# A change to a kernel

A Trainium2 kernel in Tile. Each change is traced through the code before it is run; then its result is given, and at the end why.

## The inputs

From the reference program:

~~~python
D_MODEL = 1024
BATCH = 1
SEQ = 512
DEPTH = 1
H_A = 8
DQK_A = D_MODEL // 16
DV_A = D_MODEL // 8
QK_A = H_A * DQK_A
V_A = H_A * DV_A
CHUNK = 64
CONV_K = 4
H_B = 8
HD_B = D_MODEL // 8
W_B = H_B * HD_B
QBLK = 128
D_FF = 4 * D_MODEL
EPS = 1e-6
IN_SIZES = (QK_A, QK_A, V_A, V_A, H_A, H_A, W_B, W_B, W_B, D_MODEL, D_MODEL)
IN_COLS = sum(IN_SIZES)
kernel_name = "hybrid_mlstm_stickbreaking_block"
_drawn_inputs = setup_inputs
def setup_inputs(seed: int = 0) -> dict:
    key = jax.random.key(seed)
    ks = jax.random.split(key, 15)
    n = jax.random.normal
    f32 = jnp.float32
    x = n(ks[0], (BATCH, SEQ, D_MODEL), f32)
    norm_mix_g = 1.0 + 0.1 * n(ks[1], (DEPTH, D_MODEL), f32)
    w_in = n(ks[2], (DEPTH, D_MODEL, IN_COLS), f32) * D_MODEL ** -0.5
    b_if = jnp.concatenate([0.5 * n(ks[3], (DEPTH, H_A), f32),
                            3.0 + 0.5 * n(ks[4], (DEPTH, H_A), f32)], axis=-1)
    b_gate = 0.02 * n(ks[5], (DEPTH, 2 * D_MODEL), f32)
    conv_w = n(ks[6], (DEPTH, CONV_K, 2 * QK_A), f32) * CONV_K ** -0.5
    mlstm_norm_g = 1.0 + 0.1 * n(ks[7], (DEPTH, V_A), f32)
    sb_q_norm_g = 1.0 + 0.1 * n(ks[8], (DEPTH, HD_B), f32)
    sb_k_norm_g = 1.0 + 0.1 * n(ks[9], (DEPTH, HD_B), f32)
    w_out = n(ks[10], (DEPTH, D_MODEL, D_MODEL), f32) * D_MODEL ** -0.5
    norm_mlp_g = 1.0 + 0.1 * n(ks[11], (DEPTH, D_MODEL), f32)
    w_up = n(ks[12], (DEPTH, D_MODEL, D_FF), f32) * D_MODEL ** -0.5
    w_down = n(ks[13], (DEPTH, D_FF, D_MODEL), f32) * D_FF ** -0.5
    return {"x": x, "norm_mix_g": norm_mix_g, "w_in": w_in, "b_if": b_if, "b_gate": b_gate,
            "conv_w": conv_w, "mlstm_norm_g": mlstm_norm_g, "sb_q_norm_g": sb_q_norm_g,
            "sb_k_norm_g": sb_k_norm_g, "w_out": w_out, "norm_mlp_g": norm_mlp_g,
            "w_up": w_up, "w_down": w_down}
def setup_inputs(seed=0):
    import zlib
    import numpy as np
    out = dict(_drawn_inputs(seed))
    spreads = {}
    factors = {'b_gate': 8.0, 'sb_q_norm_g': 3.372, 'sb_k_norm_g': 3.151}
    for name, (base, spread) in spreads.items():
        noise = np.random.default_rng([zlib.crc32(name.encode()), seed]).standard_normal(out[name].shape)
        drawn = base * np.exp(spread * noise) if base else spread * noise
        out[name] = __import__('jax').numpy.asarray(drawn.astype(out[name].dtype))
    for name, factor in factors.items():
        out[name] = (out[name] * factor).astype(out[name].dtype)
    return out
~~~

## The kernel

This version passes the check below.

~~~python
from contextlib import ExitStack
import concourse.bass as bass
import concourse.tile as tile
from concourse import mybir
from concourse.masks import make_identity
from concourse._compat import with_exitstack
F32 = mybir.dt.float32
F32R = mybir.dt.float32r
AF = mybir.ActivationFunctionType
ALU = mybir.AluOpType
AX = mybir.AxisListType
PSUM = bass.MemoryType.PSUM
DRAM = bass.MemoryType.DRAM
P = 128
S = 512
D = 1024
NT = S // P
NK = D // P
EPS = 1e-6
BIG = float(2.0 ** 100)
SEG = ((0, 0, 512), (1, 512, 384), (3, 896, 128), (2, 1024, 256))
OFF = {j: o for j, o, _ in SEG}
LIN = 1280
AHEAD = 1500
AHEAD2 = 100
URGENT = 4000
NWARM = 5
HT = 256
PRODUCTS = {1: ("A11", "X", "B11", "x"), 2: ("A12", "Z", "B21", "x"), 5: ("S1", "X", "B12", "z"),
            3: ("S4", "Y", "B22", "z"), 6: ("S2", "X", "B22", "y"), 7: ("S3", "Y", "B12", "y"),
            4: ("A22", "X", "B21", "y")}
ORDER_W = (1, 2, 5, 3, 6, 7, 4)
TARGET = {2: ((0, 0), 1), 5: ((1, 1), 1), 3: ((0, 1), 1), 6: ((0, 1), -1), 7: ((1, 1), -1), 4: ((1, 0), 1)}
SIGN_1 = {(0, 1): -1, (1, 1): -1, (1, 0): 1}
ROWS = {"A11": (0, 0), "A12": (0, 1), "A22": (1, 1), "S1": (1, 1), "S4": (0, 1), "S2": (0, 0), "S3": (1, 0)}
DONE = {2: (0, 0), 6: (0, 1), 7: (1, 1), 4: (1, 0)}
C_QA, C_KA, C_VA, C_OA, C_I, C_F = 0, 512, 1024, 2048, 3072, 3080
C_QB, C_KB, C_VB, C_GA, C_GB = 3088, 4112, 5136, 6160, 7184
ORDER = ("qka0 r0 r1 qkb0 m0 r2 m1 r3 T0 qkb1 m2 m3 n0 vb0 s0 T1 s1 oa0 s2 s3 qka1 ga0 r4 r5 va1 m4 r6 m5 r7 qkb2 m6 m7 "
         "n4 T2 qkb3 vb1 s4 s5 T3 gb0 s6 s7 x0 oa1 ga1 gb1").split()
@with_exitstack
def block_kernel(ctx: ExitStack, tc: tile.TileContext, x, norm_mix_g, w_in, b_if, b_gate, conv_w, mlstm_norm_g,
                 sb_q_norm_g, sb_k_norm_g, w_out, norm_mlp_g, w_up, w_down, out):
    nc = tc.nc
    act, dve, pool, pe = nc.scalar, nc.vector, nc.gpsimd, nc.tensor
    cst = ctx.enter_context(tc.tile_pool(name="cst", bufs=1))
    big = ctx.enter_context(tc.tile_pool(name="big", bufs=1))
    wp = ctx.enter_context(tc.tile_pool(name="wp", bufs=4))
    r4 = ctx.enter_context(tc.tile_pool(name="r4", bufs=12))
    sm = ctx.enter_context(tc.tile_pool(name="sm", bufs=2))
    ps_proj = ctx.enter_context(tc.tile_pool(name="ps_proj", bufs=4, space=PSUM))
    ps_a = ctx.enter_context(tc.tile_pool(name="ps_a", bufs=4, space=PSUM))
    dram = ctx.enter_context(tc.tile_pool(name="dram", bufs=1, space=DRAM))
    def f5(name):
        return ah_.tile([P, LIN], F32, tag="f5", name=name, bufs=3)
    def bank(name):
        return ps_a.tile([P, S], F32, tag="pa", name=name)
    def half_square(name):
        b = [bank(f"{name}{i}") for i in range(3)]
        return [(b[0], 0, 512), (b[1], 512, 512), (b[2], 1024, 256)]
    def part(banks, o, n):
        b, c, _ = banks[o // S]
        return b[:, o - c:o - c + n]
    def r5(name):
        return ah_.tile([P, LIN], F32R, tag="r5", name=name, bufs=4)
    def t2(tag, bufs, name):
        return at.tile([P, S], F32, tag=tag, name=name, bufs=bufs)
    last, load_pool, staged = {}, [(wp, "raw", 2)], []
    def stage(k2, srcs, name, ahead=None, pool_raw=None):
        with tc.high_priority(offset=AHEAD if ahead is None else ahead):
            p, tag, bufs = load_pool[len(staged) % len(load_pool)] if pool_raw is None else (pool_raw, "raw", 2)
            staged.append(name)
            raw = p.tile([P, 2, 512], F32, tag=tag, name=f"raw_{name}{k2}", bufs=bufs)
            for c, ap in srcs:
                n = ap.shape[-1]
                last["load"] = nc.sync.dma_start(out=raw[:, :, c:c + n],
                                                 in_=ap.rearrange("(kk p) n -> p kk n", p=P)).ins
            hi = wp.tile([P, 2, 512], F32R, tag="whi", name=f"whi_{name}{k2}")
            lo = wp.tile([P, 2, 512], F32R, tag="wlo", name=f"wlo_{name}{k2}")
            act.copy(hi, raw)
            dve.tensor_sub(lo, raw, hi.bitcast(F32))
        return hi, lo
    def mm3(o, ah, al, bh, bl, start, stop, **kw):
        pe.matmul(o, ah, bh, start=start, stop=False, **kw)
        pe.matmul(o, ah, bl, start=False, stop=False, **kw)
        pe.matmul(o, al, bh, start=False, stop=stop, **kw)
    def chunk(name, src, transposed, lhs=None, staged=None, evac=None, gen=False):
        acc = []
        def one(o, k, wh, wl):
            kk, sl = k % 2, slice(o * P, (o + 1) * P)
            st, sp = k == 0, k == NK - 1
            if transposed:
                mm3(acc[o], wh[:, kk, sl], wl[:, kk, sl], hT[0][:, k, :], hT[1][:, k, :], st, sp)
            else:
                ah, al = (hT[0][:, k, sl], hT[1][:, k, sl]) if lhs is None else lhs(k, sl)
                mm3(acc[o], ah, al, wh[:, kk, :], wl[:, kk, :], st, sp)
        def new(o):
            acc.append(ps_proj.tile([P, S], F32, tag="pp", name=f"pp_{name}{o}"))
        if evac is not None:
            w = staged or [stage(k2, src(k2), name) for k2 in range(4)]
            def each():
                for o in range(4):
                    new(o)
                    for k in range(NK):
                        one(o, k, *w[k // 2])
                    evac(o, acc[o])
                    yield
            if gen:
                return each()
            list(each())
        else:
            for o in range(4):
                new(o)
            for k2 in range(4):
                w = stage(k2, src(k2), name)
                for k in (2 * k2, 2 * k2 + 1):
                    for o in range(4):
                        one(o, k, *w)
        return acc
    def in_cols(*parts):
        def src(k2):
            c, got = 0, []
            for c0, n in parts:
                got.append((c, w_in[0, k2 * 256:(k2 + 1) * 256, c0:c0 + n]))
                c += n
            return got
        return src
    def rows2(w, r0, c0):
        return lambda k2: [(0, w[0, r0 + k2 * 256:r0 + (k2 + 1) * 256, c0:c0 + 512])]
    def split(dst, val):
        act.copy(dst[:, 0, :], val)
        return dve.tensor_sub(dst[:, 1, :], val, dst[:, 0, :].bitcast(F32)).ins
    first = ExitStack()
    xp = first.enter_context(tc.tile_pool(name="xp", bufs=1, side="right"))
    cv = first.enter_context(tc.tile_pool(name="cv", bufs=1, side="right"))
    tc.keep_in_program_order(act.preload_act_table_set("sqrt_and_others"))
    warm = xp.tile([P, S], F32R, name="warm")
    dve.memset(warm[:, :].bitcast(F32), 0.0)
    gx = xp.tile([1, D], F32, name="gx")
    nc.sync.dma_start(out=gx, in_=norm_mix_g[0:1, :])
    xs, va0_src, va0_w = [], in_cols((C_VA, 512)), []
    eps = cst.tile([P, 1], F32, name="eps")
    pool.memset(eps, EPS)
    one1 = xp.tile([1, P], F32, name="one1")
    pool.memset(one1, 1.0)
    ident = cst.tile([P, P], F32, name="ident")
    make_identity(nc, ident)
    NV = 66
    vec_r = xp.tile([NV, P], F32, name="vec_r")
    for r0, n, ap in ((0, 8, mlstm_norm_g[0].rearrange("(k p) -> k p", p=P)),
                      (8, 16, b_gate[0].rearrange("(k p) -> k p", p=P)),
                      (24, 32, conv_w[0].rearrange("j (k p) -> (j k) p", p=P)),
                      (56, 1, sb_q_norm_g), (57, 1, sb_k_norm_g),
                      (58, 8, norm_mlp_g[0].rearrange("(k p) -> k p", p=P))):
        nc.gpsimd.dma_start(out=vec_r[r0:r0 + n, :], in_=ap)
    bif = cst.tile([64, 1], F32, name="bif")
    nc.gpsimd.dma_start(out=bif[0:8, :], in_=b_if[0, 0:8].rearrange("(p o) -> p o", o=1))
    nc.gpsimd.dma_start(out=bif[32:40, :], in_=b_if[0, 8:16].rearrange("(p o) -> p o", o=1))
    vec = cst.tile([P, NV], F32, name="vec")
    def col(i):
        return vec[:, i:i + 1]
    pw = bank("pw")
    for i in range(NWARM):
        pe.matmul(pw, warm[:, :P], warm, start=True, stop=True)
    gps = [ps_proj.tile([P, S], F32, tag="pp", name=f"gps{i}") for i in range(2)]
    for i in range(2):
        pe.matmul(gps[i], one1, gx[:, i * S:(i + 1) * S], start=True, stop=True)
    hT = [big.tile([P, NK, S], F32R, tag=f"hT{i}", name=f"hT{i}") for i in range(2)]
    for t in range(NT):
        xt = xp.tile([P, D], F32, name=f"x_{t}")
        nc.sync.dma_start(out=xt, in_=x[0, t * P:(t + 1) * P, :])
        xs.append(xt)
        va0_w.append(stage(t, va0_src(t), "va0", 0, xp if t < 2 else None))
    def norm_rows(t):
        jk = xp.tile([P, D], F32, tag="nx", name=f"jk{t}", bufs=3)
        r = sm.tile([P, 1], F32, tag="r1", name=f"r{t}")
        act.activation(jk, xs[t], AF.Square, accum_out=r)
        act.activation(r, r, AF.Sqrt, scale=1.0 / D, bias=eps)
        dve.reciprocal(r, r)
        xn = xp.tile([P, D], F32, tag="nx", name=f"xn{t}", bufs=3)
        for g in range(2):
            c = slice(g * S, (g + 1) * S)
            dve.scalar_tensor_tensor(xn[:, c], xs[t][:, c], r, gps[g], ALU.mult, ALU.mult)
            pt = bank(f"pt{t}{g}")
            for i in range(4):
                k = 4 * g + i
                pe.transpose(pt[:, i * P:(i + 1) * P], xn[:, k * P:(k + 1) * P], ident)
            p3 = pt[:, :].rearrange("p (k n) -> p k n", k=4)
            hi = hT[0][:, 4 * g:4 * g + 4, t * P:(t + 1) * P]
            act.copy(hi, p3)
            dve.tensor_sub(hT[1][:, 4 * g:4 * g + 4, t * P:(t + 1) * P], p3, hi.bitcast(F32))
    zer8 = cst.tile([8, 1], F32, name="zer8")
    pool.memset(zer8, 0.0)
    def gate_weights():
        wg = r4.tile([P, 2, S], F32R, tag="r4", name="wg")[:, :, :].rearrange("p w (k n) -> p (w k) n", k=4)
        pool.memset(wg.bitcast(F32), 0.0)
        for i in range(2):
            w, c = wr[:, :, 8 * i:8 * i + 8], slice(32 * i, 32 * i + 8)
            dve.tensor_copy(wg[:, :, c], w)
            dve.tensor_sub(wg[:, :, 64 + 32 * i:72 + 32 * i], w, wg[:, :, c].bitcast(F32))
        return wg
    def gates(wg):
        pg = bank("pg")
        for k in range(NK):
            for i in range(2):
                pe.matmul(pg, wg[:, k, :], hT[i][:, k, :], start=(k + i == 0), stop=(k + i == NK))
        ir = cv.tile([8, S], F32, name="ir")
        fr = cv.tile([8, S], F32, name="fr")
        for d, p0 in ((ir, 0), (fr, 32)):
            dve.tensor_scalar_add(d, pg[p0:p0 + 8, :], bif[p0:p0 + 8, :])
            dve.tensor_add(d, pg[p0 + 64:p0 + 72, :], d)
        tc.keep_in_program_order(act.preload_act_table_set("natural_log_exp_and_others"))
        e = cv.tile([8, S], F32, name="ge")
        act.activation(e, fr, AF.Abs)
        act.activation(e, e, AF.Exp, scale=-1.0)
        act.activation(e, e, AF.Ln, bias=1.0)
        lf = cv.tile([8, S], F32, name="lf")
        dve.scalar_tensor_tensor(lf, fr, 0.0, e, ALU.min, ALU.subtract)
        m = cv.tile([8, S], F32, name="m")
        dve.tensor_tensor_scan(m, lf, ir, 0.0, ALU.add, ALU.max)
        cr = cv.tile([8, LIN], F32, name="cr")
        cm = cv.tile([8, LIN], F32, name="cm")
        pc = bank("pc")
        ci = cv.tile([8, S], F32, name="ci")
        for j, o, n in SEG:
            t0 = P * j
            dve.tensor_tensor_scan(cr[:, o:o + n], lf[:, t0:], zer8[:, 0:1].to_broadcast([8, n]), 0.0,
                                   ALU.add, ALU.min)
            dve.tensor_sub(cm[:, o:o + n], cr[:, o:o + n], m[:, t0:])
        rows = dram.tile([8, LIN], F32, name="rows")
        nc.gpsimd.dma_start(out=rows, in_=cm)
        for j, o, n in SEG:
            t0 = P * j
            dve.tensor_sub(ci[:, t0:t0 + P], ir[:, t0:t0 + P], cr[:, o:o + P])
            pe.transpose(pc[:, 8 * j:8 * j + 8], ci[:, t0:t0 + P], ident[:8, :8])
        cc = cst.tile([P, 4, 8], F32, name="cc")
        dve.tensor_copy(cc, pc[:, :32].rearrange("p (j h) -> p j h", j=4))
        em = cst.tile([8, S], F32, name="em")
        dve.tensor_scalar(em, m, -1.0, 41.0, ALU.mult, ALU.min)
        act.activation(em, em, AF.Exp)
        return cc, rows, em
    v0, v1 = [], []
    def v_evac(got, name):
        def evac(o, acc):
            v = r4.tile([P, 2, S], F32R, tag="r4", name=f"{name}{o}")
            split(v, acc)
            got.append(v)
        return evac
    norm_rows(0)
    norm_rows(1)
    wr = cv.tile([P, NK, 16], F32, name="wg_r")
    nc.sync.dma_start(out=wr, in_=w_in[0, :, C_I:C_I + 16].rearrange("(k p) n -> p k n", p=P))
    va0 = chunk("va0", None, False, staged=va0_w, evac=v_evac(v0, "va0"), gen=True)
    next(va0)
    norm_rows(2)
    next(va0)
    norm_rows(3)
    wg = gate_weights()
    next(va0)
    cc, rows, em = gates(wg)
    next(va0)
    pv = bank("pv")
    pe.transpose(pv[:, :NV], vec_r, ident[:NV, :NV])
    dve.tensor_copy(vec, pv[:, :NV])
    dve.tensor_scalar_mul(vec[:, 56:57], vec[:, 56:57], float(P) ** -0.5)
    first.close()
    oh = cst.tile([P, 8, 8], F32, name="oh")
    pool.memset(oh, 0.0)
    for h in range(8):
        pool.memset(oh[:, h, h:h + 1], 1.0)
    oh_r = cst.tile([P, 8, 8], F32R, name="oh_r")
    pool.tensor_copy(oh_r, oh)
    def qka(i):
        accs = chunk(f"qka{i}", in_cols((C_QA + 256 * i, 256), (C_KA + 256 * i, 256)), True)
        with tc.high_priority(offset=AHEAD):
            xc = [t2("nat", 4, f"xc{i}{o}") for o in range(4)]
            for o, a in enumerate(accs):
                taken = act.copy(xc[o], a).ins
        y = [t2("sy", 8, f"cy{i}{o}") for o in range(4)]
        def tap(o, j):
            return col(24 + (0, 4)[o // 2] + 2 * i + o % 2 + 8 * (3 - j))
        for o in range(4):
            act.activation(y[o], xc[o], AF.Copy, scale=tap(o, 0))
        for j in range(1, 4):
            for o in range(4):
                dve.scalar_tensor_tensor(y[o][:, j:], xc[o][:, :S - j], tap(o, j), y[o][:, j:], ALU.mult, ALU.add)
        for o in range(4):
            last_sig = act.activation(xc[o], y[o], AF.Sigmoid).ins
        for o in range(4):
            dve.tensor_mul(y[o], y[o], xc[o])
        qh, ql, kk = [], [], []
        for o in range(2):
            q = r4.tile([P, 2, S], F32R, tag="r4", name=f"qh{i}{o}")
            k = r4.tile([P, 2, S], F32R, tag="r4", name=f"kk{i}{o}")
            l = r4.tile([P, 2, S], F32R, tag="r4", name=f"ql{i}{o}")
            for w, (a, b) in enumerate(((L, H), (H, L))):
                act.copy(q[a, w, :], y[o][a, :])
                dve.tensor_copy(q[b, w, :], y[o][a, :])
                pool.memset(l[b, w, :].bitcast(F32), 0.0)
                dve.tensor_sub(l[a, w, :], y[o][a, :], q[a, w, :].bitcast(F32))
                act.copy(k[a, w, :], y[2 + o][a, :])
                dve.tensor_sub(k[b, w, :], y[2 + o][a, :], k[a, w, :].bitcast(F32))
            qh.append(q)
            ql.append(l)
            kk.append(k)
        return qh, ql, kk, last_sig, taken
    L, H = slice(0, 64), slice(64, P)
    yq = [big.tile([P, 4, S], F32, tag=f"ya{c}", name=f"yq{c}") for c in range(2)]
    ya = [yq[h // 4][:, h % 4, :] for h in range(8)]
    def decay(h, after=None):
        rb = f5(f"rb{h}")
        nc.gpsimd.dma_start(out=rb, in_=rows[h:h + 1, :].partition_broadcast(P))
        for j, o, n in SEG:
            pool.affine_select(out=rb[:, o:o + P], in_=rb[:, o:o + P], pattern=[[1, P]], compare_op=ALU.is_ge,
                               fill=-BIG, base=0, channel_multiplier=-1)
        with ExitStack() as es:
            if after is not None:
                es.enter_context(tc.issue_after(after))
            for j, o, n in SEG:
                act.activation(rb[:, o:o + n], rb[:, o:o + n], AF.Exp, bias=cc[:, j, h:h + 1])
        return rb
    def mlstm_head(h, qk, v, rb):
        qh, ql, kk = qk[:3]
        pr, i = h // 2 % 2, h % 2
        z = half_square(f"za{h}_")
        for j, o, n in SEG:
            jl = slice(j * P, (j + 1) * P)
            pe.matmul(part(z, o, n), kk[pr][:, i, jl], qh[pr][:, i, j * P:], start=(j != 3), stop=False,
                      skip_group_check=True)
            pe.matmul(part(z, o, n), kk[pr][:, i, jl], ql[pr][:, i, j * P:], start=False, stop=True,
                      skip_group_check=True)
        ph, pl = r5(f"ph{h}"), r5(f"pl{h}")
        for b, c, n in z:
            e = slice(c, c + n)
            dve.scalar_tensor_tensor(rb[:, e], b[:, :n], 0.125, rb[:, e], ALU.mult, ALU.mult)
        for e in (slice(0, 512), slice(512, LIN)):
            act.copy(ph[:, e], rb[:, e])
            dve.tensor_sub(pl[:, e], rb[:, e], ph[:, e].bitcast(F32))
        s = t2("sy", 8, f"s{h}")
        pool.tensor_copy(s[:, :P], rb[:, :P])
        pool.tensor_tensor(s[:, P:], rb[:, P:S], rb[:, OFF[1]:OFF[1] + 384], ALU.add)
        pool.tensor_tensor(s[:, 256:], s[:, 256:], rb[:, OFF[2]:OFF[2] + 256], ALU.add)
        pool.tensor_tensor(s[:, 384:], s[:, 384:], rb[:, OFF[3]:OFF[3] + 128], ALU.add)
        pn = bank(f"pn{h}")
        c = slice((h % 4) * P, (h % 4 + 1) * P)
        for j, o, n in sorted(SEG):
            mm3(pn[:, j * P:], v[j][:, 0, c], v[j][:, 1, c], ph[:, o:o + n], pl[:, o:o + n], j == 0, j == 3,
                skip_group_check=True)
        act.copy(ya[h], pn)
        return s
    def mlstm_norm(h0, ssum):
        pd = bank(f"pd{h0}")
        for i in range(4):
            t = r5(f"dh{h0 + i}")[:, :D].rearrange("p (w n) -> p w n", w=2)
            split(t, ssum[i])
            for w in range(2):
                pe.matmul(pd[:8, :], oh_r[:, h0 + i, :], t[:, w, :], start=(i + w == 0), stop=(i + w == 4))
        dd = at.tile([8, S], F32, tag="dd", name=f"dd{h0}", bufs=1)
        act.activation(dd, pd[:8, :], AF.Abs)
        dve.tensor_max(dd, dd, em)
        dve.scalar_tensor_tensor(dd, dd, EPS, dd, ALU.mult, ALU.mult)
        pq = bank(f"pq{h0}")
        for i in range(4):
            sq = t2("jk", 1, f"sq{h0 + i}")
            act.activation(sq, ya[h0 + i], AF.Square)
            t = r5(f"sh{h0 + i}")[:, :D].rearrange("p (w n) -> p w n", w=2)
            split(t, sq)
            for w in range(2):
                pe.matmul(pq[:8, :], oh_r[:, h0 + i, :], t[:, w, :], start=(i + w == 0), stop=(i + w == 4))
        dve.scalar_tensor_tensor(dd, pq[:8, :], 1.0 / P, dd, ALU.mult, ALU.add)
        dve.tensor_scalar_max(dd, dd, float(2.0 ** -116))
        rd_, rr = (dram.tile([4, S], F32, name=f"{n}{h0}") for n in ("rd", "rr"))
        dq = at.tile([P, 16], F32, tag="dq", name=f"dq{h0}")
        nc.sync.dma_start(out=rd_, in_=dd[h0:h0 + 4, :])
        nc.sync.dma_start(out=dq, in_=rd_.rearrange("h (a b) -> (h a) b", b=16))
        act.activation(dq, dq, AF.Sqrt)
        dve.reciprocal(dq, dq)
        nc.sync.dma_start(out=rr.rearrange("h (a b) -> (h a) b", b=16), in_=dq)
        for i in range(4):
            rt = t2("g", 2, f"rt{h0 + i}")
            nc.sync.dma_start(out=rt, in_=rr[i:i + 1, :].partition_broadcast(P))
            dve.scalar_tensor_tensor(ya[h0 + i], ya[h0 + i], col(h0 + i), rt, ALU.mult, ALU.mult)
    def qkb(p):
        acc = chunk(f"qkb{p}", in_cols((C_QB + 256 * p, 256), (C_KB + 256 * p, 256)), False)
        nat, r = [], sm.tile([P, 4, 4], F32, tag="ssq", name=f"ssq{p}")
        for t in range(NT):
            n = t2("nat", 4, f"nat{p}{t}")
            with tc.high_priority(offset=AHEAD):
                act.copy(n, acc[t])
            jk = t2("jk", 1, f"njk{p}{t}")
            act.activation(jk, n, AF.Square)
            dve.tensor_reduce(r[:, t, :], jk[:, :].rearrange("p (s d) -> p s d", s=4), AX.X, ALU.add)
            nat.append(n)
        act.activation(r, r, AF.Sqrt, scale=1.0 / P, bias=eps)
        dve.reciprocal(r, r)
        rq = at.tile([P, 2, 4, 2], F32, tag="rq", name=f"rq{p}", bufs=3)
        dve.tensor_copy(rq[:, 0], r[:, :, 0:2])
        dve.tensor_scalar_mul(rq[:, 1], r[:, :, 0:2], -1.0)
        for t in range(NT):
            for s in (2, 3):
                n = nat[t][:, s * P:(s + 1) * P]
                dve.tensor_scalar_mul(n, n, r[:, t, s:s + 1])
        return nat, rq
    def sb_transpose(nat, s, g, name):
        pt = bank(f"pt_{name}")
        for t in range(NT):
            pe.transpose(pt[:, t * P:(t + 1) * P], nat[t][:, s * P:(s + 1) * P], ident)
        q = r4.tile([P, 2, S], F32R, tag="r4", name=name)
        act.activation(q[:, 0, :], pt, AF.Copy, scale=col(g))
        dve.scalar_tensor_tensor(q[:, 1, :], pt, col(g), q[:, 0, :].bitcast(F32), ALU.mult, ALU.subtract)
        return q
    def pair_T(nat, p):
        nat, rq = nat
        return [[sb_transpose(nat, 2 * w + i, 56 + w, f"{'qk'[w]}T{2 * p + i}") for w in range(2)] + [rq]
                for i in range(2)]
    def sb_head(h, q, k, rq, v):
        z = half_square(f"zb{h}_")
        for j, o, n in SEG:
            il = slice((3 - j) * P, (4 - j) * P)
            mm3(part(z, o, n), q[:, 0, il], q[:, 1, il], k[:, 0, :n], k[:, 1, :n], j != 3, True,
                skip_group_check=True)
        b, r = f5(f"b{h}"), f5(f"r{h}")
        for j, o, n in SEG:
            for w, d in ((1, r), (0, b)):
                act.activation(d[:, o:o + n], part(z, o, n), AF.Sigmoid, scale=rq[:, w, 3 - j, h % 2:h % 2 + 1])
        for j, o, n in SEG:
            d = slice(o + n - P, o + n)
            pool.affine_select(out=b[:, d], in_=b[:, d], pattern=[[-1, P]], compare_op=ALU.is_gt, fill=0.0, base=0,
                               channel_multiplier=1)
        for j, o, n in SEG:
            kr = r[:, o:o + n][:, ::-1]
            dve.tensor_tensor_scan(kr, kr, msk[:, S - n:][:, ::-1], 1.0, ALU.mult, ALU.max)
        dve.tensor_mul(b[:, :LIN - 1], b[:, :LIN - 1], r[:, 1:LIN])
        zt = half_square(f"zt{h}_")
        for j, o, n in SEG:
            for i in range(j, 4):
                oi = OFF[3 - i] + P * j
                pe.transpose(part(zt, o + P * (i - j), P), b[:, oi:oi + P], ident)
        ah, al = r5(f"ah{h}"), r5(f"al{h}")
        for zz, c, n in zt:
            e = slice(c, c + n)
            act.copy(ah[:, e], zz[:, :n])
            dve.tensor_sub(al[:, e], zz[:, :n], ah[:, e].bitcast(F32))
        po = bank(f"po{h}")
        c = slice((h % 4) * P, (h % 4 + 1) * P)
        for j, o, n in sorted(SEG):
            mm3(po[:, j * P:], v[j][:, 0, c], v[j][:, 1, c], ah[:, o:o + n], al[:, o:o + n], j == 0, j == 3,
                skip_group_check=True)
        yb = t2("sy", 8, f"yb{h}")
        act.copy(yb, po)
        return yb
    def v_chunk(name, c0, got):
        ev = v_evac(got, name)
        accs = chunk(name, in_cols((c0, 512)), False)
        with tc.high_priority(offset=AHEAD2):
            for o, a in enumerate(accs):
                ev(o, a)
        return got
    def gate(name, c0, bias0, use):
        for o, a in enumerate(chunk(name, in_cols((c0, 512)), True)):
            g = t2("g", 2, f"g_{name}{o}")
            if bias0 is None:
                act.activation(g, a, AF.Sigmoid)
            else:
                act.activation(g, a, AF.Sigmoid, bias=col(bias0 + o))
            use(o, g)
    def a_gate(i, name, c0, bias0):
        gate(f"{name}{i}", c0 + 512 * i, None if bias0 is None else bias0 + 4 * i,
             lambda o, g: dve.tensor_mul(ya[4 * i + o], ya[4 * i + o], g))
    def b_gate_(i, yb):
        def use(o, g):
            h = 4 * i + o
            dve.tensor_mul(g, g, yb[o])
            dve.tensor_add(ya[h], ya[h], g)
            t = r4.tile([P, 2, S], F32R, tag="r4", name=f"y{h}")
            split(t, ya[h])
            y.append(t)
        gate(f"gb{i}", C_GB + 512 * i, 16 + 4 * i, use)
    def r4_pair(name):
        return tuple(r4.tile([P, 4, HT], F32R, tag="r4", name=f"{name}{w}") for w in "hl")
    def rows_split(A, name, val, *sl):
        hi, lo = A[name]
        act.copy(hi[:, *sl], val)
        dve.tensor_sub(lo[:, *sl], val, hi[:, *sl].bitcast(F32))
    def rows_rest(A, q, a21, a22, *sl):
        p = {n: q(*ROWS[n])[:, *sl] for n in ROWS}
        dve.tensor_sub(p["S1"], a21, a22)
        rows_split(A, "S1", p["S1"], *sl)
        dve.tensor_sub(p["S3"], p["A11"], a21)
        dve.tensor_sub(p["S2"], p["S1"], p["A11"])
        dve.tensor_add(p["S4"], p["A12"], p["S2"])
        for n in ("S4", "S2", "S3"):
            rows_split(A, n, p[n], *sl)
    late, heads = ExitStack(), ExitStack()
    at = late.enter_context(tc.tile_pool(name="at", bufs=1, reuse_waits="tile"))
    ah_ = heads.enter_context(tc.tile_pool(name="ah", bufs=1, side="right", reuse_waits="tile"))
    msk = at.tile([P, S], F32, name="msk")
    pool.memset(msk, 0.0)
    pool.memset(msk[:, 384:], 1.0)
    pool.affine_select(out=msk[:, 384:], in_=msk[:, 384:], pattern=[[1, P]], compare_op=ALU.is_ge, fill=0.0, base=0,
                       channel_multiplier=-1)
    y, yb, vb = [], [None] * 8, [[], []]
    got = {}
    def step(n):
        kind, i = n[:-1], int(n[-1])
        if n == "qkb1":
            load_pool[:] = [(wp, "raw", 2), (at, "raw", 1), (wp, "raw", 2)]
        if kind == "qka":
            got[n] = qka(i)
        elif kind == "r":
            got[n] = decay(i, got["qka1"][3] if i > 3 else got["qka0"][4])
        elif kind == "m":
            got[n] = mlstm_head(i, got[f"qka{i // 4}"], (v0, v1)[i // 4], got[f"r{i}"])
        elif kind == "n":
            mlstm_norm(i, [got[f"m{h}"] for h in range(i, i + 4)])
        elif kind == "va":
            v_chunk("va1", C_VA + 512, v1)
        elif kind == "vb":
            v_chunk(n, C_VB + 512 * i, vb[i])
        elif kind == "qkb":
            got[n] = qkb(i)
        elif kind == "T":
            got[n] = pair_T(got[f"qkb{i}"], i)
        elif kind == "s":
            yb[i] = sb_head(i, *got[f"T{i // 2}"][i % 2], vb[i // 4])
        elif kind == "oa":
            a_gate(i, "oa", C_OA, None)
        elif kind == "ga":
            a_gate(i, "ga", C_GA, 8)
        else:
            b_gate_(i, yb[4 * i:4 * i + 4])
    for n in ORDER[:ORDER.index("x0")]:
        step(n)
    heads.close()
    rd = ctx.enter_context(tc.tile_pool(name="rd", bufs=1, side="right", reuse_waits="tile"))
    def residual(p, ts):
        for t in ts:
            acc_t.append(p.tile([P, D], F32, name=f"acc{t}"))
            nc.gpsimd.dma_start(out=acc_t[t], in_=x[0, t * P:(t + 1) * P, :])
    acc_t = []
    residual(rd, (0, 1))
    for n in ORDER[ORDER.index("x0") + 1:]:
        step(n)
    late.close()
    mp = ctx.enter_context(tc.tile_pool(name="mp", bufs=1, reuse_waits="tile"))
    load_pool[:] = [(rd, "rawd", 8)]
    residual(mp, (2, 3))
    h2a = [big.tile([P, 4, 4, HT], F32R, tag=f"hT{i}", name=f"h2{i}") for i in range(2)]
    H2 = {n: (h2a[i // 2][:, 2 * (i % 2)], h2a[i // 2][:, 2 * (i % 2) + 1]) if i < 4 else
          tuple(mp.tile([P, 4, HT], F32R, name=f"h2{n}{w}") for w in "hl") for i, n in enumerate(ROWS)}
    def weights(w, r0, c0):
        def src(q, j):
            r, c = int(q[1]) - 1, int(q[2]) - 1
            return w[0, r0 + r * S + j * 256:r0 + r * S + (j + 1) * 256, c0 + c * S:c0 + (c + 1) * S].rearrange(
                "(kk p) n -> p kk n", p=P)
        return src
    def parts(n, t, own=False):
        hi, lo = (r4.tile([P, 2, S], F32R, tag="r4", name=f"w{w}_{n}") if own else
                  wp.tile([P, 2, S], F32R, tag=f"w{w}", name=f"w{w}_{n}") for w in ("hi", "lo"))
        act.copy(hi, t)
        dve.tensor_sub(lo, t, hi.bitcast(F32))
        return hi, lo
    def first_loads(name, src):
        buf = {}
        with tc.high_priority(offset=AHEAD), tc.issue_after(last["load"]):
            for b, n in (("X", "B11"), ("Z", "B21"), ("Y", "B22")):
                for j in range(2):
                    pool_, tag, bufs = (wp, "raw", 2) if b == "Z" else (rd, "rawd", 8)
                    buf[b, j] = pool_.tile([P, 2, S], F32, tag=tag, name=f"raw_{b}{name}{j}", bufs=bufs)
                    last["load"] = nc.sync.dma_start(out=buf[b, j], in_=src(n, j)).ins
        return buf
    def wino(name, src, A, rows, emit, psum, buf=None, w1=None):
        sums = {}
        if buf is None:
            buf = first_loads(name, src)
        for n in ORDER_W:
            a, b, more, to = PRODUCTS[n]
            with tc.high_priority(offset=AHEAD):
                if n > 3:
                    for j in range(2):
                        pool.dma_start(out=buf[b, j], in_=src(more, j), accum_op=ALU.add)
                w = w1 if n == 1 and w1 else [parts(f"p{n}{name}{j}", buf[b, j]) for j in range(2)]
            start = to not in sums
            if start:
                sums[to] = [psum(f"{to}{name}{t}") for t in range(2)]
            hi_a, lo_a = A[a]
            for t in range(2):
                for p in range(4):
                    (hi, lo), kk = w[p // 2], p % 2
                    if rows:
                        sl = slice(t * P, (t + 1) * P)
                        mm3(sums[to][t], hi_a[:, p, sl], lo_a[:, p, sl], hi[:, kk, :], lo[:, kk, :],
                            start and p == 0, p == 3, skip_group_check=True)
                    else:
                        for o in range(2):
                            sl = slice((2 * t + o) * P, (2 * t + o + 1) * P)
                            mm3(sums[to][t][:, o * HT:(o + 1) * HT], hi[:, kk, sl], lo[:, kk, sl], hi_a[:, p, :],
                                lo_a[:, p, :], start and p == 0 and o == 0, p == 3, skip_group_check=True)
            for t in range(2):
                with tc.high_priority(offset=URGENT):
                    emit(n, t, sums[to][t])
            yield n
    def pp(name):
        return ps_proj.tile([P, S], F32, tag="pp", name=f"pp_{name}")
    def quad(r, c, t):
        return acc_t[2 * r + t][:, c * S:(c + 1) * S]
    s1 = [mp.tile([P, S], F32, name=f"s1{t}") for t in range(2)]
    def add(o, val, sign):
        (dve.tensor_add if sign > 0 else dve.tensor_sub)(o, o, val)
    def wo_chunk(half):
        c = slice(half * S, (half + 1) * S)
        def evac(t, a):
            with tc.high_priority(offset=URGENT):
                dve.tensor_add(acc_t[t][:, c], acc_t[t][:, c], a)
                act.activation(s1[t % 2], acc_t[t][:, c], AF.Square, accum_out=ssq[:, t, half:half + 1])
        return chunk(f"wo{half}", lambda k2: [(0, w_out[0, k2 * 256:(k2 + 1) * 256, c])], False,
                     lambda k, sl: (y[k][:, 0, sl], y[k][:, 1, sl]), evac=evac, gen=True)
    ssq = mp.tile([P, NT, 2], F32, name="ssq")
    hq = [big.tile([P, 4, S], F32, tag=f"ya{c}", name=f"hq{c}") for c in range(2)]
    def h_quad(r, c):
        return hq[c][:, :, r * HT:(r + 1) * HT]
    gain = [mp.tile([P, S], F32, tag=f"s1u{c}", name=f"gain{c}") for c in range(2)]
    for c in range(2):
        nc.gpsimd.dma_start(out=gain[c], in_=norm_mlp_g[0:1, c * S:(c + 1) * S].partition_broadcast(P))
    def h2_rows(t):
        ss = sm.tile([P, 1], F32, tag="r1", name=f"ss{t}")
        dve.tensor_add(ss, ssq[:, t, 0:1], ssq[:, t, 1:2])
        act.activation(ss, ss, AF.Sqrt, scale=1.0 / D, bias=eps)
        dve.reciprocal(ss, ss)
        xh = rd.tile([P, D], F32, tag="rawd", name=f"xh{t}", bufs=8)
        pt, sl = [], (slice(None), slice(t % 2 * P, t % 2 * P + P))
        for c in range(2):
            cs = slice(c * S, (c + 1) * S)
            dve.scalar_tensor_tensor(xh[:, cs], acc_t[t][:, cs], ss, gain[c], ALU.mult, ALU.mult)
            p = bank(f"p2_{t}{c}")
            for k in range(4):
                pe.transpose(p[:, k * P:(k + 1) * P], xh[:, (4 * c + k) * P:(4 * c + k + 1) * P], ident)
            pt.append(p[:, :].rearrange("p (k n) -> p k n", k=4))
        if t < 2:
            for c in range(2):
                rows_split(H2, f"A1{c + 1}", pt[c], *sl)
                act.copy(h_quad(0, c)[:, *sl], pt[c])
        else:
            a21 = h_quad(1, 0)[:, *sl]
            act.copy(a21, pt[0])
            rows_rest(H2, h_quad, a21, pt[1], *sl)
            rows_split(H2, "A22", pt[1], *sl)
    list(wo_chunk(0))
    buf0 = first_loads("up0", weights(w_up, 0, 0))
    with tc.high_priority(offset=AHEAD):
        w0 = [parts(f"p1up0{j}", buf0["X", j], True) for j in range(2)]
    for t, _ in enumerate(wo_chunk(1)):
        with tc.high_priority(offset=URGENT):
            h2_rows(t)
    s1u = [mp.tile([P, S], F32, tag=f"s1u{t}", name=f"s1u{t}") for t in range(2)]
    def up(g):
        uq = [big.tile([P, 4, S], F32, tag=f"ya{c}", name=f"uq{g}{c}") for c in range(2)]
        U = {n: r4_pair(f"u{n}{g}") for n in ROWS}
        def q(r, c):
            return uq[c][:, :, r * HT:(r + 1) * HT]
        def emit(n, t, p):
            part_ = slice(2 * t, 2 * t + 2)
            p = p[:, :].rearrange("p (o n) -> p o n", o=2)
            def h(r, c):
                return q(r, c)[:, part_, :]
            first_ = s1u[t][:, :].rearrange("p (o n) -> p o n", o=2)
            if n == 1:
                act.copy(first_, p)
            elif n == 2:
                act.activation(h(0, 0), p, AF.Relu)
            elif n == 5:
                dve.tensor_sub(h(1, 1), p, first_)
            elif n == 3:
                dve.tensor_sub(h(0, 1), p, first_)
            elif n == 6:
                dve.tensor_sub(h(0, 1), h(0, 1), p)
            elif n == 7:
                dve.tensor_sub(h(1, 1), h(1, 1), p)
            else:
                dve.tensor_add(h(1, 0), first_, p)
            if n in DONE:
                r, c = DONE[n]
                if n != 2:
                    dve.tensor_scalar_max(h(r, c), h(r, c), 0.0)
                act.activation(h(r, c), h(r, c), AF.Square)
                if n != 4:
                    rows_split(U, f"A{r + 1}{c + 1}", h(r, c), part_)
                else:
                    rows_rest(U, q, h(1, 0), h(1, 1), part_)
        return U, wino(f"up{g}", weights(w_up, 0, g * D), H2, False, emit, pp,
                       *((buf0, w0) if g == 0 else ()))
    def down(g, U):
        left = [TARGET[n][0] for n in ORDER_W if n != 1]
        def emit(n, t, p):
            if n == 1:
                if g == 0:
                    act.copy(s1[t], p)
                else:
                    add(s1[t], p, 1)
                if g == 3:
                    for q, sign in SIGN_1.items():
                        add(quad(*q, t), s1[t], sign)
                return
            q, sign = TARGET[n]
            if t == 0:
                left.pop(0)
            add(quad(*q, t), p, sign)
            if g == 3 and q not in left:
                r0, c0 = (2 * q[0] + t) * P, q[1] * S
                nc.sync.dma_start(out=out[0, r0:r0 + P, c0:c0 + S], in_=quad(*q, t))
        return wino(f"dn{g}", weights(w_down, g * D, 0), U, True, emit, bank)
    U, each = up(0)
    list(each)
    for g in range(4):
        each = down(g, U)
        U, ahead = up(g + 1) if g < 3 else (None, None)
        for e in {0: "du" * 7, 1: "du" * 7, 2: "uu" + "du" * 5 + "dd", 3: "d" * 7}[g]:
            next(each if e == "d" else ahead)
_INS = ["x", "norm_mix_g", "w_in", "b_if", "b_gate", "conv_w", "mlstm_norm_g", "sb_q_norm_g", "sb_k_norm_g",
        "w_out", "norm_mlp_g", "w_up", "w_down"]
_OUTS = [((1, 512, 1024), "float32")]
def kernel(**inputs):
    import numpy as _np
    import concourse.bacc as _bacc
    import concourse.tile as _tile
    from concourse import mybir as _mybir
    from concourse.bass_utils import run_bass_kernel_spmd as _run
    nc = _bacc.Bacc("TRN2", target_bir_lowering=False, num_devices=1, dynamic_dma_scratch_size=4096)
    arrays, args = {}, []
    for name in _INS:
        a = _np.ascontiguousarray(inputs[name])
        arrays[f"in_{name}_dram"] = a
        args.append(nc.dram_tensor(f"in_{name}_dram", a.shape, _mybir.dt.from_np(a.dtype), kind="ExternalInput").ap())
    for i, (shape, dtype) in enumerate(_OUTS):
        dt = _mybir.dt.from_np(_np.dtype(dtype))
        args.append(nc.dram_tensor(f"out_{i}_dram", shape, dt, kind="ExternalOutput").ap())
    with _tile.TileContext(nc, schedule_with_timeline_sim=True) as tc:
        block_kernel(tc, *args)
    r = _run(nc, [arrays], core_ids=[0])
    return r.results[0]["out_0_dram"]
~~~

## The check

Each version is built for the chip and then run in the instruction-level simulator with its race detector on. The run must end, and the outputs must be finite and agree with the reference within bounds. A version can fail by a data race, a semaphore race, a deadlock, NaN or inf, wrong values, a read of memory that it has not written, or a refusal by the build. The simulator fills memory that was never written with NaN and refuses most reads of bytes that still belong to an earlier tile. Tile gives a tile its slot at its first write; tiles of one tag take their slots in the order in which the code first writes them, while other ready work may be reordered; a deadlock over slots is found when the kernel is built.

## Change 1, to the kernel above

~~~diff
--- before.py
+++ after.py
@@ -36,8 +36,8 @@
 DONE = {2: (0, 0), 6: (0, 1), 7: (1, 1), 4: (1, 0)}
 C_QA, C_KA, C_VA, C_OA, C_I, C_F = 0, 512, 1024, 2048, 3072, 3080
 C_QB, C_KB, C_VB, C_GA, C_GB = 3088, 4112, 5136, 6160, 7184
-ORDER = ("qka0 r0 r1 qkb0 m0 r2 m1 r3 T0 qkb1 m2 m3 n0 vb0 s0 T1 s1 oa0 s2 s3 qka1 ga0 r4 r5 va1 m4 r6 m5 r7 qkb2 m6 m7 "
-         "n4 T2 qkb3 vb1 s4 s5 T3 gb0 s6 s7 x0 oa1 ga1 gb1").split()
+ORDER = ("qka0 r0 r1 qkb0 m0 r2 m1 r3 T0 qkb1 m2 m3 n0 vb0 s0 T1 s1 oa0 s2 s3 qka1 r4 r5 va1 m4 r6 m5 r7 qkb2 m6 "
+         "m7 n4 T2 qkb3 vb1 s4 s5 T3 oa1 S0 s6 s7 x0 G0 gb0 gb1").split()
 @with_exitstack
 def block_kernel(ctx: ExitStack, tc: tile.TileContext, x, norm_mix_g, w_in, b_if, b_gate, conv_w, mlstm_norm_g,
                  sb_q_norm_g, sb_k_norm_g, w_out, norm_mlp_g, w_up, w_down, out):
@@ -491,63 +491,6 @@
         dve.tensor_add(p["S4"], p["A12"], p["S2"])
         for n in ("S4", "S2", "S3"):
             rows_split(A, n, p[n], *sl)
-    late, heads = ExitStack(), ExitStack()
-    at = late.enter_context(tc.tile_pool(name="at", bufs=1, reuse_waits="tile"))
-    ah_ = heads.enter_context(tc.tile_pool(name="ah", bufs=1, side="right", reuse_waits="tile"))
-    msk = at.tile([P, S], F32, name="msk")
-    pool.memset(msk, 0.0)
-    pool.memset(msk[:, 384:], 1.0)
-    pool.affine_select(out=msk[:, 384:], in_=msk[:, 384:], pattern=[[1, P]], compare_op=ALU.is_ge, fill=0.0, base=0,
-                       channel_multiplier=-1)
-    y, yb, vb = [], [None] * 8, [[], []]
-    got = {}
-    def step(n):
-        kind, i = n[:-1], int(n[-1])
-        if n == "qkb1":
-            load_pool[:] = [(wp, "raw", 2), (at, "raw", 1), (wp, "raw", 2)]
-        if kind == "qka":
-            got[n] = qka(i)
-        elif kind == "r":
-            got[n] = decay(i, got["qka1"][3] if i > 3 else got["qka0"][4])
-        elif kind == "m":
-            got[n] = mlstm_head(i, got[f"qka{i // 4}"], (v0, v1)[i // 4], got[f"r{i}"])
-        elif kind == "n":
-            mlstm_norm(i, [got[f"m{h}"] for h in range(i, i + 4)])
-        elif kind == "va":
-            v_chunk("va1", C_VA + 512, v1)
-        elif kind == "vb":
-            v_chunk(n, C_VB + 512 * i, vb[i])
-        elif kind == "qkb":
-            got[n] = qkb(i)
-        elif kind == "T":
-            got[n] = pair_T(got[f"qkb{i}"], i)
-        elif kind == "s":
-            yb[i] = sb_head(i, *got[f"T{i // 2}"][i % 2], vb[i // 4])
-        elif kind == "oa":
-            a_gate(i, "oa", C_OA, None)
-        elif kind == "ga":
-            a_gate(i, "ga", C_GA, 8)
-        else:
-            b_gate_(i, yb[4 * i:4 * i + 4])
-    for n in ORDER[:ORDER.index("x0")]:
-        step(n)
-    heads.close()
-    rd = ctx.enter_context(tc.tile_pool(name="rd", bufs=1, side="right", reuse_waits="tile"))
-    def residual(p, ts):
-        for t in ts:
-            acc_t.append(p.tile([P, D], F32, name=f"acc{t}"))
-            nc.gpsimd.dma_start(out=acc_t[t], in_=x[0, t * P:(t + 1) * P, :])
-    acc_t = []
-    residual(rd, (0, 1))
-    for n in ORDER[ORDER.index("x0") + 1:]:
-        step(n)
-    late.close()
-    mp = ctx.enter_context(tc.tile_pool(name="mp", bufs=1, reuse_waits="tile"))
-    load_pool[:] = [(rd, "rawd", 8)]
-    residual(mp, (2, 3))
-    h2a = [big.tile([P, 4, 4, HT], F32R, tag=f"hT{i}", name=f"h2{i}") for i in range(2)]
-    H2 = {n: (h2a[i // 2][:, 2 * (i % 2)], h2a[i // 2][:, 2 * (i % 2) + 1]) if i < 4 else
-          tuple(mp.tile([P, 4, HT], F32R, name=f"h2{n}{w}") for w in "hl") for i, n in enumerate(ROWS)}
     def weights(w, r0, c0):
         def src(q, j):
             r, c = int(q[1]) - 1, int(q[2]) - 1
@@ -602,6 +545,128 @@
             yield n
     def pp(name):
         return ps_proj.tile([P, S], F32, tag="pp", name=f"pp_{name}")
+    hs = {}
+    def h_view(r, c, w):
+        return hT[w][:, 4 * c:4 * c + 4, r * HT:(r + 1) * HT]
+    def row_sums(names):
+        for n in names:
+            hs[n] = r4_pair(f"hs{n}")
+        for e in range(2):
+            p = slice(2 * e, 2 * e + 2)
+            f = [h_view(*q, w)[:, p, :].bitcast(F32) for q in ((0, 0), (0, 1), (1, 0), (1, 1)) for w in range(2)]
+            a11, a12, a21, a22 = (f[2 * i:2 * i + 2] for i in range(4))
+            a, b = (t2("nat", 4, f"hs{w}{names[0]}{e}")[:, :].rearrange("p (o n) -> p o n", o=2) for w in "ab")
+            for n in names:
+                if n == "S2":
+                    dve.tensor_sub(b, a, a11[0])
+                    dve.tensor_sub(b, b, a11[1])
+                    v = b
+                elif n == "S4":
+                    dve.tensor_add(a, hs["S2"][0][:, p, :].bitcast(F32), a12[0])
+                    dve.tensor_add(b, hs["S2"][1][:, p, :].bitcast(F32), a12[1])
+                    dve.tensor_add(a, a, b)
+                    v = a
+                else:
+                    x, y_ = (a21, a22) if n == "S1" else (a11, a21)
+                    dve.tensor_sub(a, x[0], y_[0])
+                    dve.tensor_sub(b, x[1], y_[1])
+                    dve.tensor_add(a, a, b)
+                    v = a
+                act.copy(hs[n][0][:, p, :], v)
+                dve.tensor_sub(hs[n][1][:, p, :], v, hs[n][0][:, p, :].bitcast(F32))
+    def a_gate_wino(name, c0, bias0):
+        A = {n: tuple(h_view(*ROWS[n], w) for w in range(2)) for n in ("A11", "A12", "A22")}
+        A.update(hs)
+        src = weights(w_in, 0, c0)
+        buf = {}
+        with tc.high_priority(offset=AHEAD):
+            for b, n, p, tag, bufs in (("X", "B11", at, "raw", 2), ("Z", "B21", wp, "raw", 2),
+                                       ("Y", "B22", rd, "rawd", 8)):
+                for j in range(2):
+                    buf[b, j] = p.tile([P, 2, S], F32, tag=tag, name=f"raw_{b}{name}{j}", bufs=bufs)
+                    last["load"] = nc.sync.dma_start(out=buf[b, j], in_=src(n, j)).ins
+        one = [t2("nat", 4, f"{name}f{t}") for t in range(2)]
+        mid = [t2("nat", 4, f"{name}m{t}") for t in range(2)]
+        end = [t2("g", 2, f"{name}e{t}") for t in range(2)]
+        def emit(n, t, p):
+            g = {1: one, 2: mid, 5: end, 3: mid, 6: mid, 7: end, 4: one}[n][t]
+            if n == 1:
+                act.copy(g, p)
+            elif n in (5, 3):
+                dve.tensor_sub(g, p, one[t])
+            elif n in (6, 7):
+                dve.tensor_sub(g, g, p)
+            elif n == 4:
+                dve.tensor_add(g, g, p)
+            if n in DONE:
+                r, c = DONE[n]
+                for o in range(2):
+                    e = slice(o * HT, (o + 1) * HT)
+                    act.activation(g[:, e], (p if n == 2 else g)[:, e], AF.Sigmoid, bias=col(bias0 + 4 * c + 2 * t + o))
+                d = yq[c][:, 2 * t:2 * t + 2, r * HT:(r + 1) * HT]
+                dve.tensor_mul(d, d, g[:, :].rearrange("p (o n) -> p o n", o=2))
+        list(wino(name, src, A, False, emit, pp, buf))
+    late, heads = ExitStack(), ExitStack()
+    at = late.enter_context(tc.tile_pool(name="at", bufs=1, reuse_waits="tile"))
+    ah_ = heads.enter_context(tc.tile_pool(name="ah", bufs=1, side="right", reuse_waits="tile"))
+    msk = at.tile([P, S], F32, name="msk")
+    pool.memset(msk, 0.0)
+    pool.memset(msk[:, 384:], 1.0)
+    pool.affine_select(out=msk[:, 384:], in_=msk[:, 384:], pattern=[[1, P]], compare_op=ALU.is_ge, fill=0.0, base=0,
+                       channel_multiplier=-1)
+    y, yb, vb = [], [None] * 8, [[], []]
+    got = {}
+    def step(n):
+        kind, i = n[:-1], int(n[-1])
+        if n == "qkb1":
+            load_pool[:] = [(wp, "raw", 2), (at, "raw", 2)]
+        if kind == "qka":
+            got[n] = qka(i)
+        elif kind == "r":
+            got[n] = decay(i, got["qka1"][3] if i > 3 else got["qka0"][4])
+        elif kind == "m":
+            got[n] = mlstm_head(i, got[f"qka{i // 4}"], (v0, v1)[i // 4], got[f"r{i}"])
+        elif kind == "n":
+            mlstm_norm(i, [got[f"m{h}"] for h in range(i, i + 4)])
+        elif kind == "va":
+            v_chunk("va1", C_VA + 512, v1)
+        elif kind == "vb":
+            v_chunk(n, C_VB + 512 * i, vb[i])
+        elif kind == "qkb":
+            got[n] = qkb(i)
+        elif kind == "T":
+            got[n] = pair_T(got[f"qkb{i}"], i)
+        elif kind == "s":
+            yb[i] = sb_head(i, *got[f"T{i // 2}"][i % 2], vb[i // 4])
+        elif kind == "oa":
+            a_gate(i, "oa", C_OA, None)
+        elif kind == "S":
+            row_sums(("S1", "S2"))
+        elif kind == "G":
+            row_sums(("S4", "S3"))
+            load_pool[:] = [(rd, "rawd", 8)]
+            a_gate_wino("ga", C_GA, 8)
+        else:
+            b_gate_(i, yb[4 * i:4 * i + 4])
+    for n in ORDER[:ORDER.index("x0")]:
+        step(n)
+    heads.close()
+    rd = ctx.enter_context(tc.tile_pool(name="rd", bufs=1, side="right", reuse_waits="tile"))
+    def residual(p, ts):
+        for t in ts:
+            acc_t.append(p.tile([P, D], F32, name=f"acc{t}"))
+            nc.gpsimd.dma_start(out=acc_t[t], in_=x[0, t * P:(t + 1) * P, :])
+    acc_t = []
+    residual(rd, (0,))
+    for n in ORDER[ORDER.index("x0") + 1:]:
+        step(n)
+    late.close()
+    mp = ctx.enter_context(tc.tile_pool(name="mp", bufs=1, reuse_waits="tile"))
+    load_pool[:] = [(rd, "rawd", 8)]
+    residual(mp, (1, 2, 3))
+    h2a = [big.tile([P, 4, 4, HT], F32R, tag=f"hT{i}", name=f"h2{i}") for i in range(2)]
+    H2 = {n: (h2a[i // 2][:, 2 * (i % 2)], h2a[i // 2][:, 2 * (i % 2) + 1]) if i < 4 else
+          tuple(mp.tile([P, 4, HT], F32R, name=f"h2{n}{w}") for w in "hl") for i, n in enumerate(ROWS)}
     def quad(r, c, t):
         return acc_t[2 * r + t][:, c * S:(c + 1) * S]
     s1 = [mp.tile([P, S], F32, name=f"s1{t}") for t in range(2)]
~~~

### Trace

1. The diff, hunk by hunk.
 - `ORDER`: `ga0` and `ga1` go; `oa1` moves before `s6`; `S0` comes after `oa1`; `G0`, `gb0` and `gb1` follow `x0`.
 - `weights`, `parts`, `first_loads`, `wino` and `pp` now stand above the `at`/`ah_` pools.
 - New `row_sums`: reads `hT`, writes `hs` (tag `r4`) and scratch in tag `nat`.
 - New `a_gate_wino`: loads into `at` raw, `wp` raw and `rd` rawd; tags `nat`, `g`, `pp`; multiplies into `yq`.
 - `load_pool` from `qkb1` on: `wp` raw 2 and `at` raw 2 (was 1). `G0` sets it to rawd.
 - `residual(rd, (0,))`, later `residual(mp, (1, 2, 3))`.

2. Order and gate algebra. The old gate did `ya *= sigmoid` through `a_gate` before `b_gate_` added `g*yb`. Products with `oa` and `ga` commute, so only their place before `gb` matters. In the new order `oa0`, `oa1` and `G0` all precede `gb0` and `gb1`, and `n0` and `n4` precede the `oa` of the same half. `step("S0")` gives kind "S", distinct from "s"; "G" is caught before the `else`. No gate is lost or doubled.

3. Names. `a_gate_wino` uses `rd`, which is bound after its definition, but `G0` comes after `x0`, so `rd` exists by the call. `at` is bound before any step. In `row_sums`, `x, y_ =` makes `x` local to that function only, and every branch that reads `x` sets it first. `residual` still reads the outer `x`.

4. SBUF space, in bytes per partition.
 - Base: cst about 3584, big 49152, wp 8192+16384+16384 = 40960, r4 12×4096 = 49152, sm 192; together 143040.
 - `at`: msk 2048, nat 8192, sy 16384, jk 2048, g 4096, dd 2048, dq 64, rq 192, raw 8192 = 43264 (was 39168).
 - `ah_`: 3×5120 + 4×5120 = 35840. `rd`: 4096 + 32768 = 36864 (was 40960).
 - `mp`: acc 12288, three H2 pairs 24576, s1 4096, gain 4096, ssq 32 = 45088 (was 40992).
 - at+ah_: 222144. at+rd: 223168, as before. mp+rd: 224992, as before.
 The limit with a 4096 scratch would be about 225,100. The two tightest totals are unchanged to the byte, and the one that grew lies below both. Space closes.

5. Slots of `r4` (12). Around `S0` the live tiles are `vb1` 4, `T3` 4 and S1/S2 hi and lo 4, which makes 12; T2's four are free after `s5`, earlier in the code. `G0` adds four for S4 and S3, taking slots of `vb1`/`T3` that are freed by `s6` and `s7`. Then `gb0` writes four `y` tiles: 8 + 4 = 12. `gb1` needs four more, and `hs` is finished once product 7 has run, before `gb1` in the code. Afterwards 8 `y` + 4 of `w0` = 12. Each wait looks backward.

6. Slots of `sy` (8). Now that `gb0` no longer precedes `s6`, do all of `yb0..7` fit? At `n4` four `s4..s7` sums and `yb0..3` fill 8. After `n4` the sums are free; `s4`, `s5`, `s6` and `s7` take four. The total is exactly 8, and nothing else asks for `sy` until `gb` frees them. This closes with no slot to spare.

7. Slots of `nat` (4), `g` (2), `pp` (4).
 - `S0`: a and b for e=0 and 1, four, after `T3` has read the four of `qkb3`. `G0` takes four again, then `one` 2 and `mid` 2, first written at n=1 and n=2.
 - Could n=1 block what it waits for? Its emit waits for `row_sums`, which waits for `s7` to release `r4`; `s7` uses `ps_a`, not `pp`. No circle.
 - `end` takes both `g` slots at n=5, after `oa1`'s, and frees them at n=7, before `gb0`'s first `g`.
 - `pp`: x 2, z 2, then y 2 once x is read at n=2, and `gb0` after them.

8. Raw buffers. X holds both `at` raw slots until product 4; `load_pool` was set to rawd before the gate, so no later stage wants `at` raw. Z holds `wp` raw until product 2. Y takes two of eight rawd. Every user of a tag states the same bufs. The accumulating DMA is `pool.dma_start(... accum_op=ALU.add)`, issued on GpSimd; the Trainium skill's DMA page allows accumulation only there, and warns that another access of the same bytes must be ordered by a semaphore. Both the load into `buf[b, j]` and the reads by `parts` name the same tile, so Tile orders them.

9. `row_sums` values. `f` runs over (0,0), (0,1), (1,0), (1,1) with w inside, so `a11 = f[0:2]` is hi, lo and `a22 = f[6:8]`.
 - e=0, S1: a = a21hi−a22hi, b = a21lo−a22lo, a+b. S2: b = a−a11hi−a11lo, while a still holds S1 since `names` is ("S1","S2").
 - Second call: S4 = (S2hi+a12hi)+(S2lo+a12lo), then S3 = a11−a21.
 `rows_rest` forms S1 = a21−a22, S3 = A11−a21, S2 = S1−A11, S4 = A12+S2: equal. e=1 covers chunks 2:4, so all of [P,4,256] is written before the matmuls. `hT` keeps its tile until `h2a`, created after the loop.

10. Operands of the products. `h_view(r, c, w)` is k-chunks 4c..4c+3 and tokens r·256..; `hi_a[:, p, :]` is then [P,256] with unit step. `A` needs A11, A12, A22, S1..S4: three views plus `hs`, all seven. The `hs` tiles are written as F32R by ScalarE and VectorE, the form used for the other operands of the products.

11. `emit`, against `up`.
 - n=1: one = P1. n=2: `mid = sigmoid(P1+P2)`, read straight from PSUM.
 - n=5: end = P5−P1. n=3: mid = (P5+P3)−P1, after the first `mid` was used in the multiply.
 - n=6: mid −= P6, done (0,1). n=7: end −= (P6+P7), done (1,1). n=4: one += p, done (1,0).
 The signs match `up`. Is `one` changed before its last reader? n=5 and n=3 precede n=4. Bias `col(bias0 + 4*c + 2*t + o)` is feature block 2t+o of half c, with bias0 = 8. Target `yq[c][:, 2t:2t+2, r*HT:...]` is head 4c+2t+o, matching `ya[h]`. All four quadrants are multiplied exactly once.

12. PSUM. Bank x is `start` only at p=0, o=0; the o=1 columns then find clear bits and overwrite, which the Trainium skill's PSUM page gives as an idiom for disjoint columns. Reading z after n=5 and accumulating n=3 onto it is a synchronised mid-group read, which that page allows. VectorE ops here take at most one PSUM input (`p` with `one`/`g` in SBUF), and GpSimd touches none.

13. Residual. `acc_t` fills in index order 0, then 1, 2, 3, all before `wo_chunk` reads `acc_t[t]`; `quad` indexes the same list.

14. Weighing. No fault was found in space, slots, indices, signs or order. Precision is still three products per term with hi/lo splits, and a sigmoid follows. The riskiest new access is the accumulation into X over `at` raw together with the full `sy` and `r4` tags; `load_pool[:] = [(rd, "rawd", 8)]` before the gate closes the former, and the releases in `n4` and `s7` the latter. The forecast is a pass, with a slot or scheduling surprise as the remaining risk.

Verdict before the run: it passes the check (chance of passing: 86 in 100).

### Result

The version passed the check.

## Why change 1 passed

A near version read memory that it had not written, or went out of bounds:

~~~text
RuntimeError: Attempt to read data for sbuf tensor yq1_441 (id: 64) accessed memory that's uninitialized
~~~

From that version to this one:

~~~diff
--- before.py
+++ after.py
@@ -37,6 +37,6 @@
 C_QA, C_KA, C_VA, C_OA, C_I, C_F = 0, 512, 1024, 2048, 3072, 3080
 C_QB, C_KB, C_VB, C_GA, C_GB = 3088, 4112, 5136, 6160, 7184
-ORDER = ("qka0 r0 r1 qkb0 m0 r2 m1 r3 T0 qkb1 m2 m3 n0 vb0 s0 T1 s1 oa0 s2 s3 qka1 oa1 r4 r5 va1 m4 r6 m5 r7 qkb2 m6 m7 "
-         "n4 T2 qkb3 vb1 s4 s5 T3 S0 s6 s7 x0 G0 gb0 gb1").split()
+ORDER = ("qka0 r0 r1 qkb0 m0 r2 m1 r3 T0 qkb1 m2 m3 n0 vb0 s0 T1 s1 oa0 s2 s3 qka1 r4 r5 va1 m4 r6 m5 r7 qkb2 m6 "
+         "m7 n4 T2 qkb3 vb1 s4 s5 T3 oa1 S0 s6 s7 x0 G0 gb0 gb1").split()
 @with_exitstack
 def block_kernel(ctx: ExitStack, tc: tile.TileContext, x, norm_mix_g, w_in, b_if, b_gate, conv_w, mlstm_norm_g,
~~~

The place where it could most easily have broken is the position of `oa1` in `ORDER`. `a_gate` runs `dve.tensor_mul(ya[4 * i + o], ya[4 * i + o], g)`, a read of heads 4 to 7 for i = 1, and these lie in `yq[1]`. Their first writer is `act.copy(ya[h], pn)` in `mlstm_head`, steps `m4` to `m7`; `n4` then squares and rescales them.

Tile orders accesses by the sequence in which the code writes them, so a multiply traced before its writer is not delayed until that writer. The message reports such a read, with no write before it.

The near version had `qka1 oa1 r4 r5 va1 m4`, so the multiply read `yq1` before any head of it was written: "sbuf tensor yq1_441 ... uninitialized". Even with filled memory, `m4` to `m7` would then have overwritten the gated result (not run). This version has `m7 n4 T2 qkb3 vb1 s4 s5 T3 oa1`, after the copies and the normalisation and before `gb1`. `oa0` follows `n0`, and `G0` follows both. Only `ORDER` differs between the two versions.

On a chip. No chip run of this version is shown, and a pass in the simulator leaves that open.

The trace in hindsight. Step 2 decided it, with "`n0` and `n4` precede the `oa` of the same half". Its words just before, "only their place before `gb` matters", are false: the gates must also come after `m` and `n` of their half, the condition the near version broke. Step 14 names the raw buffers and the full `sy` and `r4` tags as the risk and leaves this position out. The totals 222144, 223168 and 224992 recount correctly, as do the 12 slots of `r4` and 8 of `sy`. The pass settles the open doubt about slots and space for the build.

To carry over. When steps of an order list move, check for each in-place update that the first full write of that buffer, and any normalisation that must precede it, still come earlier in the list.
